# A change to a kernel

A Trainium2 kernel in raw Bass. Each change is traced through the code before it is run; then its result is given, and at the end why.

## The inputs

From the reference program:

~~~python
D_MODEL = 1024
BATCH = 1
SEQ = 256
DEPTH = 2
N_EVEN = (DEPTH + 1) // 2
N_ODD = DEPTH // 2
D_PLE = 256
D_FF = 2816
EPS = 1e-6
N_NORMS = 5
NEG_BIG = -1e30
F_MIN = 1e-6
LB_MAX = 0.999
A_HEADS = 8
A_HEAD_DIM = 64
A_WIDTH = A_HEADS * A_HEAD_DIM
A_CHUNK = 128
B_HEADS = 4
B_KEY_DIM = 128
B_VAL_DIM = 128
B_KW = B_HEADS * B_KEY_DIM
B_VW = B_HEADS * B_VAL_DIM
B_CHUNK = 64
EVEN_IN = 2 * A_WIDTH + 2 * B_KW + 2 * B_VW
EVEN_OUT = A_WIDTH + B_VW
C_HEADS = 8
C_NOPE = 128
C_ROPE = 64
C_V = 128
C_QK = C_NOPE + C_ROPE
Q_LORA = 384
KV_LORA = 256
ODD_IN = Q_LORA + KV_LORA + C_ROPE
ATTN_BLOCK = 128
ROPE_THETA = 10000.0
ATTN_SCALE = C_QK ** -0.5
DEPTH_2 = 1
ATTN_HEADS = 6
ATTN_HEAD_DIM = 64
ATTN_WIDTH = ATTN_HEADS * ATTN_HEAD_DIM
MOBA_BLOCK = 256
MOBA_TOPK = 3
MOBA_QUERY_CHUNK = 64
SSD_HEADS = 6
SSD_HEAD_DIM = 64
SSD_WIDTH = SSD_HEADS * SSD_HEAD_DIM
SSD_GROUPS = 2
SSD_STATE = 128
SSD_CONV = 4
SSD_CHUNK = 128
XBC_WIDTH = SSD_WIDTH + 2 * SSD_GROUPS * SSD_STATE
def setup_inputs(seed=0):
    out = dict(first_inputs(seed))
    for name, value in second_inputs(seed + 1).items():
        if name != "x":
            out[name + "_2"] = value
    return out
def setup_inputs(seed=0):
    import zlib
    import numpy as np
    out = dict(_drawn_inputs(seed))
    spreads = {}
    factors = {'gmlp_v_norm': 8.0,
     'gmlp_b_s': 8.0,
     'hgrn_out_norm': 8.0,
     'mla_q_a_norm': 8.0,
     'mla_kv_a_norm': 8.0,
     'mla_q_norm': 8.0,
     'mla_k_norm': 8.0,
     'conv_b_2': 7.12,
     'd_skip_2': 23.657,
     'ssd_norm_2': 15.111,
     'norm_ffn_2': 2.918,
     'norm_mix_2': 3.086,
     'dt_bias_2': 2.812,
     'a_log_2': 3.428,
     'pool_scale_2': 8.0}
    for name, (base, spread) in spreads.items():
        noise = np.random.default_rng([zlib.crc32(name.encode()), seed]).standard_normal(out[name].shape)
        drawn = base * np.exp(spread * noise) if base else spread * noise
        out[name] = __import__('jax').numpy.asarray(drawn.astype(out[name].dtype))
    for name, factor in factors.items():
        out[name] = (out[name] * factor).astype(out[name].dtype)
    return out
~~~

## The kernel

This version passes the check below. Parts that the changes do not touch are left out, as marked.

~~~python
import math
from contextlib import ExitStack
import concourse.bass as bass
from concourse import mybir
class Steps:
    def __init__(self, sem, names, calls=1):
        self.sem, self.names, self.calls, self.said = sem, names, calls, 0
    def after(self, name, call=0):
        return call * len(self.names) + self.names.index(name) + 1
    def done(self, instruction, name, call=0):
        self.said += 1
        assert self.said == self.after(name, call), (name, self.names[(self.said - 1) % len(self.names)])
        instruction.then_inc(self.sem, 1)
def build_block(nc, io, out):
    f32, f32r, i32 = mybir.dt.float32, mybir.dt.float32r, mybir.dt.int32
    ALU, ACT, AX = mybir.AluOpType, mybir.ActivationFunctionType, mybir.AxisListType
    P = 128
    T, D = io["x"].shape[1:]
    TT = T // P
    KT = D // P
    FF = io["ffn_w_gate"].shape[3]
    HC = 256
    NCH = FF // HC
# ... lines 24 to 30 stand in the diff
    base, total = [], 0
    for name in PLAN:
        base.append(total)
        total += SLOTS_OF[name]
    FEATURES_OF = {"ffn": [KT], "even": [KT, KT], "ple": [2, KT], "mla": [KT, 5, KT], "hybrid": [KT, KT]}
    features_base, banks_so_far, calls_so_far = [], 0, 0
    call_base, bank_base = [], []
# ... lines 38 to 44 left out
            calls_so_far += c > 0 and name == "even"
    GAINS, MIX2, FFN2, QA, KVA, BS, LB, QN, KN = 0, 80, 88, 96, 99, 101, 109, 113, 114
    ROWS_A = 115
    CONVW, CONVB, ROWS_B = 0, 28, 35
    with ExitStack() as stack:
        def sb(name, shape, dt=f32):
# ... lines 51 to 59 stand in the diff
        htl = sb("htl", [P, KT, T], f32r)
        silu_g = sb("silu_g", [P, TT, HC])
        prod = sb("prod", [P, TT, HC])
        prod_h = sb("prod_h", [P, 2, T], f32r)
        prod_l = sb("prod_l", [P, 2, T], f32r)
        r_diag = silu_g[:, 0, :].rearrange("p (t n) -> p t n", t=TT)
        ident = sb("ident", [P, P])
        rows_a = sb("rows_a", [P, P])
        rows_b = sb("rows_b", [P, P])
        cols = sb("cols", [P, ROWS_A])
        conv_cols = sb("conv_cols", [P, ROWS_B])
        r_row = sb("r_row", [P, T])
        ones = sb("ones", [P, P])
        mean_sq = sb("mean_sq", [P, TT])
        rstd = sb("rstd", [P, TT])
        minus_half = sb("minus_half", [P, 16])
        gain_row = sb("gain_row", [P, D])
        vnorm = sb("vnorm", [P, 512])
        onorm = sb("onorm", [P, 128])
        qk_norm = sb("qk_norm", [P, 2, 64])
        ssd_gain = sb("ssd_gain", [P, 384])
        pool_gain = sb("pool_gain", [P, 256])
        dt_bias = sb("dt_bias", [P, 6])
        a_log = sb("a_log", [P, 6])
        d_skip = sb("d_skip", [P, 6])
        inv_freq = sb("inv_freq", [P, 32])
        pos_i = sb("pos_i", [P, TT], i32)
        lb = sb("lb", [P, 3, 4])
        arena = sb("arena", [P, 20552])
# ... lines 89 to 91 left out
        raw_loaded = [sem(f"raw_loaded{r}") for r in range(RING)]
        high_ready = sem("high_ready")
        split_ready = sem("split_ready")
        weights_used = sem("weights_used")
# ... lines 96 to 111 left out
        silu_ready = sem("silu_ready")
        prod_ready = sem("prod_ready")
        prod_turned = sem("prod_turned")
        prod_high = sem("prod_high")
        prod_low = sem("prod_low")
# ... lines 117 to 121 left out
            def __init__(self, s):
                self.sem, self.n = s, 0
            def __call__(self, eng, instruction):
                self.n += 1
                instruction.then_inc(self.sem, 1)
                eng.wait_ge(self.sem, self.n)
# ... lines 128 to 134 stand in the diff
        def raw_view(n, k, w):
            return raw[:, n % RING, 0:k * w].rearrange("p (k n) -> p k n", k=k)
        width = [SLOT] * total
        for s, name in enumerate(PLAN):
            if name == "mla":
                width[base[s] + 2] = 8 * 192
# ... lines 141 to 146 left out
        def split_high(act, n):
            act.wait_ge(raw_loaded[n % RING], 32 * (n // RING + 1))
            if n >= RING:
                act.wait_ge(weights_used, n - RING + 1)
            nc.scalar.activation(wh[:, n % RING, 0:width[n]], raw[:, n % RING, 0:width[n]], ACT.Copy)\
              .then_inc(high_ready, 1)
        def split_low(dve, n):
            dve.wait_ge(high_ready, n + 1)
            nc.vector.tensor_tensor(wl[:, n % RING, 0:width[n]], raw[:, n % RING, 0:width[n]],
                                    wh[:, n % RING, 0:width[n]].bitcast(f32), ALU.subtract)\
              .then_inc(split_ready, 1)
        class Ahead:
            def __init__(self, split):
                self.split, self.n = split, 0
            def through(self, eng, n):
                while self.n <= min(n, total - 1):
                    self.split(eng, self.n)
                    self.n += 1
            def before(self, eng, n):
                self.through(eng, n + RING - 1)
        act_ahead, dve_ahead = Ahead(split_high), Ahead(split_low)
        def take_slot(pe, n):
            pe.wait_ge(split_ready, n + 1)
        def product(o, xh, xl, a, b, first, last):
            nc.tensor.matmul(o, xh, b, start=first, stop=False)
            nc.tensor.matmul(o, xh, a, start=False, stop=False)
            return nc.tensor.matmul(o, xl, a, start=False, stop=last)
        def by_rows(outs, k, n, kk, w, first, last, off=0, cols_n=None):
            c = cols_n or w
            a, b = wh[:, n % RING, kk * w + off:kk * w + off + c], wl[:, n % RING, kk * w + off:kk * w + off + c]
            for tt in range(TT):
                m = product(outs[tt], hth[:, k, tt * P:(tt + 1) * P], htl[:, k, tt * P:(tt + 1) * P], a, b, first, last)
            return m
        def by_columns(o, k, n, kk, w, off, first, last):
            c = kk * w + off
            a, b = wh[:, n % RING, c:c + P], wl[:, n % RING, c:c + P]
            nc.tensor.matmul(o, b, hth[:, k, :], start=first, stop=False)
            nc.tensor.matmul(o, a, hth[:, k, :], start=False, stop=False)
            return nc.tensor.matmul(o, a, htl[:, k, :], start=False, stop=last)
        def project_out(pe, s, c, n, by_halves=True, rest=None, order=(0, 1, 2, 3)):
            for j in range(4):
                take_slot(pe, n + j)
                turned_by(pe, s, c, j + 1)
                pieces = [(kk, half, tt) for kk in range(2) for half in range(2) for tt in range(TT)]
                if j == 3:
                    pieces.sort(key=lambda v: v[1] if by_halves else v[2])
                for i, (kk, half, tt) in enumerate(pieces):
                    k, at = 2 * order[j] + kk, kk * D + half * 512
                    m = product(bank(4 + 2 * tt + half), hth[:, k, tt * P:(tt + 1) * P], htl[:, k, tt * P:(tt + 1) * P],
                                wh[:, (n + j) % RING, at:at + 512], wl[:, (n + j) % RING, at:at + 512], j + kk == 0, j + kk == 4)
# ... lines 197 to 200 left out
                m.then_inc(weights_used, 1)
        def load_square(sp, n, w, order=(0, 1, 2, 3)):
            v = w.rearrange("(k p) n -> p k n", p=P)
            for s, b in enumerate(order):
                load_slot(sp, n + s, [(raw_view(n + s, 2, D)[:, j:j + 1, :], v[:, 2 * b + j:2 * b + j + 1, :])
                                      for j in range(2)])
        def load_columns(sp, n, w, c0, c):
            v = w.rearrange("(k p) n -> p k n", p=P)
            for s in range(2):
                load_slot(sp, n + s, [(raw_view(n + s, 4, c)[:, 2 * j:2 * j + 2, :],
                                       v[:, 4 * s + 2 * j:4 * s + 2 * j + 2, c0:c0 + c]) for j in range(2)])
        def rows_product(pe, n, outs, first_of=None, halfway=None):
            for half in range(2):
                take_slot(pe, n + half)
                for kk in range(4):
                    if first_of is not None and kk % 2 == 0:
                        turned_by(pe, first_of, 0, 2 * half + kk // 2 + 1)
                    m = by_rows(outs, 4 * half + kk, n + half, kk, 512, half + kk == 0, half + kk == 4)
                m.then_inc(weights_used, 1)
                if half == 0 and halfway is not None:
                    halfway()
        def columns_product(pe, n, outs, w, first_of=None):
            for half in range(2):
                take_slot(pe, n + half)
                for kk in range(4):
                    if first_of is not None and kk % 2 == 0:
                        turned_by(pe, first_of, 0, 2 * half + kk // 2 + 1)
                    for j, o in enumerate(outs):
                        m = by_columns(o, 4 * half + kk, n + half, kk, w, j * P, half + kk == 0, half + kk == 4)
                m.then_inc(weights_used, 1)
        def turn_bank(b, n_k, src, to):
            for k in range(2 * b, min(2 * b + 2, n_k)):
                for tt in range(TT):
                    at = (k % 2) * T + tt * P
                    m = nc.tensor.transpose(ps[:, to, at:at + P], src[:, tt, k * P:(k + 1) * P], ident[:, :])
            m.then_inc(turned, 1)
        def turn_x(pe, s, b, to):
# ... lines 238 to 241 left out
            turn_bank(b, KT, x, to)
        def turn_act(act, s, c, n_k, gain=None, banks=(0, 1, 2, 3), dst=None, part=None, order=(0, 1, 2, 3)):
            dst = hth if dst is None else dst
            for i in range(*(part or (0, (n_k + 1) // 2))):
                b = order[i]
                act.wait_ge(turned, bank_base[s][c] + i + 1)
                for k in range(2 * b, min(2 * b + 2, n_k)):
                    o = (k % 2) * T
                    g = 1.0 if gain is None else cols[:, gain + k:gain + k + 1]
                    m = nc.scalar.activation(dst[:, k, :], ps[:, banks[b], o:o + T], ACT.Copy, scale=g)
                m.then_inc(cols_high, 1)
        def turn_dve(dve, s, c, n_k, gain=None, banks=(0, 1, 2, 3), dst=None, dst_h=None, part=None, order=(0, 1, 2, 3)):
            dst = htl if dst is None else dst
            dst_h = hth if dst_h is None else dst_h
            for i in range(*(part or (0, (n_k + 1) // 2))):
                b = order[i]
                dve.wait_ge(cols_high, bank_base[s][c] + i + 1)
                for k in range(2 * b, min(2 * b + 2, n_k)):
                    o = (k % 2) * T
                    g = 1.0 if gain is None else cols[:, gain + k:gain + k + 1]
                    m = nc.vector.scalar_tensor_tensor(out=dst[:, k, :], in0=ps[:, banks[b], o:o + T], scalar=g,
                                                       in1=dst_h[:, k, :].bitcast(f32), op0=ALU.mult, op1=ALU.subtract)
# ... lines 264 to 266 left out
        def norm_act(act, s, gain, banks=(0, 1, 2, 3)):
            if gain is not None:
                turn_act(act, s, 0, KT, gain, banks, part=(0, 2))
                act_ahead.through(act, base[s] + 1)
# ... lines 271 to 284 left out
        def norm_dve(dve, s, gain, banks=(0, 1, 2, 3)):
            turn_dve(dve, s, 0, KT, gain, banks, part=(0, 2))
            dve_ahead.through(dve, base[s] + 1)
# ... lines 288 to 304 left out
        def add_result(dve, s, scale):
            dve_ahead.before(dve, base[s] + SLOTS_OF[PLAN[s]] - 1)
            for half in range(2):
                if half == 0:
                    dve.wait_ge(half_ready, len([p for p in PLAN[:s] if p != "ple"]) + 1)
                else:
                    dve.wait_ge(weights_used, base[s] + SLOTS_OF[PLAN[s]])
# ... lines 312 to 315 left out
        def ffn_load(sp, n, w_gate, w_up, w_down):
# ... lines 317 to 319 left out
            def gate_up(slot, half, c0):
                v = raw_view(slot, 4, 2 * HC)
                return [(v[:, :, 0:HC], g[:, 4 * half:4 * half + 4, bass.ds(c0, HC)]),
                        (v[:, :, HC:2 * HC], u[:, 4 * half:4 * half + 4, bass.ds(c0, HC)])]
            def down(slot, k0):
                v = raw_view(slot, 2, D)
# ... lines 326 to 337 stand in the diff
                m = by_rows([bank(b), bank(b + 1)], k, place, k % 4, 2 * HC, k == 0, k == KT - 1)
                if k % 4 == 3:
                    m.then_inc(weights_used, 1)
            def down(place, first, last, halfway=None):
                h, l = (last_h, last_l) if last else (prod_h, prod_l)
                pieces = [(kk, tt, half) for kk in range(2) for tt in range(TT) for half in range(2)]
                if last:
                    pieces.sort(key=lambda v: v[2])
                for i, (kk, tt, half) in enumerate(pieces):
                    at = kk * D + half * 512
                    m = product(bank(4 + 2 * tt + half), h[:, kk, tt * P:(tt + 1) * P], l[:, kk, tt * P:(tt + 1) * P],
                                wh[:, place % RING, at:at + 512], wl[:, place % RING, at:at + 512],
                                first and kk == 0, last and kk == 1)
                    if last and i == 3:
                        m.then_inc(half_ready, 1)
                    if halfway is not None and i == 3:
                        halfway()
                m.then_inc(weights_used, 1)
            def turn_product(b=2):
                for kk in range(2):
                    for tt in range(TT):
# ... lines 359 to 373 stand in the diff
            if s == 0:
                turn_x(pe, s, 2, FFN_BANKS[2])
                turn_x(pe, s, 3, FFN_BANKS[3])
            take_slot(pe, n)
            for b in range(4):
                turned_by(pe, s, 0, b + 1)
                if b == 2:
                    take_slot(pe, n + 1)
                for k in (2 * b, 2 * b + 1):
                    gate_up(n + b // 2, k)
# ... lines 384 to 386 left out
            for half in range(2):
                take_slot(pe, n + 2 + half)
                for kk in range(4):
                    gate_up(n + 2 + half, 4 * half + kk, 2)
                if half == 0:
                    pe.wait_ge(prod_ready, f * NCH + 1)
                    turn_product(0)
            pe.wait_ge(prod_low, f * NCH + 1)
            take_slot(pe, n + 4)
# ... lines 396 to 403 stand in the diff
            c = NCH - 1
            for half in range(2):
                take_slot(pe, n + 3 * c - 1 + half)
                for kk in range(4):
                    gate_up(n + 3 * c - 1 + half, 4 * half + kk)
            pe.wait_ge(prod_low, c + f * NCH)
            take_slot(pe, n + 3 * c + 1)
            down(n + 3 * c + 1, False, False, turn_last)
            pe.wait_ge(prod_low, (f + 1) * NCH)
# ... lines 413 to 488 stand in the diff
        last_h, last_l = hth[:, KT - 2:KT, :], htl[:, KT - 2:KT, :]
        FFN_GAIN = [GAINS, GAINS + 2 * KT, GAINS + 5 * KT, GAINS + 7 * KT, FFN2]
        fs = {s: PLAN[:s].count("ffn") for s in range(len(PLAN))}
        ple_gate = Steps(sem("ple_act"), ["sigmoid0", "sigmoid1", "squares0", "squares1"], 2)
        ple_vector = Steps(sem("ple_dve"), ["product0", "product1"], 2)
        ple_rstd = Steps(sem("ple_pool"), ["rstd0", "rstd1"], 2)
        p_loaded = sem("p_loaded")
        tile_ready = sem("tile_ready")
        p_rows = arena[:, 0:TT * HC].rearrange("p (t n) -> p t n", t=TT)
# ... lines 498 to 502 left out
        def ple_load(sp, s, l):
            n = base[s]
            v = io["ple_w_proj"][l].rearrange("(k p) n -> p k n", p=P)
            load_slot(sp, n, [(raw_view(n, 2, D)[:, j:j + 1, :], v[:, j:j + 1, :]) for j in range(2)])
            load_square(sp, n + 1, io["ple_w_gate"][l])
        PLE_BANKS = (4, 6, 5, 7)
        def ple_pe(pe, s, l):
# ... lines 510 to 516 left out
            for kk in range(2):
                for tt in range(TT):
                    for half in range(2):
                        c = kk * D + half * 512
                        m = product(bank(2 * tt + half), prod_h[:, kk, tt * P:(tt + 1) * P], prod_l[:, kk, tt * P:(tt + 1) * P],
                                    wh[:, n % RING, c:c + 512], wl[:, n % RING, c:c + 512], kk == 0, kk == 1)
            m.then_inc(weights_used, 1)
            turned_by(pe, s, 1, 4)
            project_out(pe, s, 1, n + 1, by_halves=False)
        def ple_act(act, s, l):
# ... lines 527 to 530 left out
            turn_act(act, s, 0, 2, dst=prod_h)
# ... lines 532 to 534 left out
            act_ahead.before(act, n + 4)
            for tt in range(TT):
                if tt == 0:
                    act.wait_ge(tile_ready, l + 1)
                else:
                    act.wait_ge(weights_used, n + 5)
# ... lines 541 to 553 left out
        def ple_dve(dve, s, l):
            n = base[s]
            turn_dve(dve, s, 0, 2, dst=prod_l, dst_h=prod_h)
            turn_dve(dve, s, 1, KT, GAINS + (5 * l + 3) * KT, PLE_BANKS)
            dve_ahead.before(dve, n + 4)
# ... lines 559 to 583 left out
        def scaled_rows(dst, b, func, w=512):
            for tt in range(TT):
                m = nc.scalar.activation(dst[:, tt, :], bank(b + tt, w), func, scale=rstd[:, tt:tt + 1])
# ... lines 587 to 625 left out
        EV_ACT = Steps(sem("even_act"), ["sigmoid", "log", "exp_km", "exp_mid", "exp_b", "exp_ke", "exp_gap", "exp_last", "v", "w_cols",
                                         "av", "u", "keys", "g", "o_copied", "o_squared"])
        EV_DVE = Steps(sem("even_dve"), ["f", "floor", "cum", "diff_mid", "diff_end", "diff_gap", "diff_last", "queries", "keys0",
                                         "decayed", "v_squares", "keys1", "v_normed", "gate", "states", "masked", "o_squares"])
# ... lines 630 to 641 left out
        def even_pe(pe, s):
            n = base[s]
            def scores(h):
                pe.wait_ge(EV_POOL.sem, EV_POOL.after("kd_zeros"))
                pe.wait_ge(EV_DVE.sem, EV_DVE.after(f"keys{h // 2}"))
# ... lines 647 to 659 left out
            pe.wait_ge(EV_DVE.sem, EV_DVE.after("f"))
            rows_product(pe, n + 4, [bank(4), bank(5)])
            pe.wait_ge(EV_POOL.sem, EV_POOL.after("w_masked"))
            pe.wait_ge(EV_DVE.sem, EV_DVE.after("queries"))
            for h in range(AH):
                m = nc.tensor.transpose(ps[:, 2 + h // 4, (h % 4) * P:(h % 4 + 1) * P], e_w[:, h, :], ident[:, :])
            EV_PE.done(m, "w_turned")
            rows_product(pe, n + 6, [bank(6), bank(7)])
# ... lines 668 to 673 stand in the diff
            EV_PE.done(m, "keys_turned")
            pe.wait_ge(EV_ACT.sem, EV_ACT.after("v"))
            rows_product(pe, n + 8, [bank(4), bank(5)])
            scores(2)
            pe.wait_ge(EV_ACT.sem, EV_ACT.after("av"))
            rows_product(pe, n + 10, [bank(6), bank(7)])
# ... lines 680 to 687 left out
            pe.wait_ge(EV_DVE.sem, EV_DVE.after("v_normed"))
# ... lines 689 to 693 left out
            pe.wait_ge(EV_DVE.sem, EV_DVE.after("masked"))
# ... lines 695 to 713 left out
        def even_act(act, s):
# ... lines 715 to 718 left out
            act_ahead.before(act, n + 1)
            act.wait_ge(EV_DVE.sem, EV_DVE.after("f"))
            EV_ACT.done(nc.scalar.activation(e_f, e_f, ACT.Sigmoid), "sigmoid")
            act_ahead.before(act, n + 2)
            act.wait_ge(EV_DVE.sem, EV_DVE.after("floor"))
            EV_ACT.done(nc.scalar.activation(e_last, e_f, ACT.Ln), "log")
            act_ahead.before(act, n + 3)
            act.wait_ge(EV_DVE.sem, EV_DVE.after("diff_mid"))
# ... lines 727 to 729 left out
            act.wait_ge(EV_DVE.sem, EV_DVE.after("diff_end"))
            EV_ACT.done(nc.scalar.activation(e_ke, e_ke, ACT.Exp), "exp_ke")
            act.wait_ge(EV_DVE.sem, EV_DVE.after("diff_gap"))
            EV_ACT.done(nc.scalar.activation(e_gap, e_gap, ACT.Exp), "exp_gap")
            act.wait_ge(EV_DVE.sem, EV_DVE.after("diff_last"))
            EV_ACT.done(nc.scalar.activation(e_last, e_last, ACT.Exp), "exp_last")
            act_ahead.before(act, n + 4)
            act_ahead.before(act, n + 5)
            rms(act, s)
            act.wait_ge(weights_used, n + 6)
            EV_ACT.done(scaled_rows(e_v, 4, ACT.Copy), "v")
            act.wait_ge(EV_PE.sem, EV_PE.after("w_turned"))
            EV_ACT.done(nc.scalar.activation(e_wt, ps[:, 2:4, :], ACT.Copy), "w_cols")
            act_ahead.before(act, n + 7)
            act.wait_ge(weights_used, n + 8)
            EV_ACT.done(scaled_rows(e_av, 6, ACT.Gelu_apprx_tanh), "av")
            act_ahead.before(act, n + 9)
            act.wait_ge(weights_used, n + 10)
            EV_ACT.done(scaled_rows(e_u, 4, ACT.Gelu_apprx_tanh), "u")
            act.wait_ge(EV_PE.sem, EV_PE.after("keys_turned"))
            EV_ACT.done(nc.scalar.activation(e_keys, ps[:, 1:3, :], ACT.Copy), "keys")
            act_ahead.before(act, n + 11)
            act.wait_ge(weights_used, n + 12)
            EV_ACT.done(scaled_rows(e_g, 6, ACT.Silu), "g")
            act.wait_ge(EV_PE.sem, EV_PE.after("o"))
            EV_ACT.done(nc.scalar.activation(e_o, ps[:, 6:8, :], ACT.Copy), "o_copied")
            act.wait_ge(EV_DVE.sem, EV_DVE.after("v_squares"))
# ... lines 757 to 759 left out
            act_ahead.before(act, n + 12)
            turn_act(act, s, 1, KT, part=(2, 4))
            act_ahead.before(act, n + 15)
        def even_pool(pool, s):
# ... lines 764 to 769 left out
            pool.wait_ge(EV_DVE.sem, EV_DVE.after("cum"))
# ... lines 771 to 776 left out
            pool.wait_ge(EV_DVE.sem, EV_DVE.after("v_squares"))
            pool_link(pool, nc.gpsimd.tensor_scalar(e_ss, e_ss, 1.0 / AD, EPS, ALU.mult, ALU.add))
            EV_POOL.done(nc.gpsimd.tensor_tensor(e_rs, e_ss, minus_half[:, 0:16], ALU.pow), "v_rstd")
            pool.wait_ge(EV_DVE.sem, EV_DVE.after("o_squares"))
            pool_link(pool, nc.gpsimd.tensor_scalar(e_os, e_os, 1.0 / P, EPS, ALU.mult, ALU.add))
            EV_POOL.done(nc.gpsimd.tensor_tensor(e_or, e_os, minus_half[:, 0:8], ALU.pow), "o_rstd")
        def even_dve(dve, s):
# ... lines 784 to 786 left out
            dve_ahead.before(dve, n + 1)
            rms_row(dve, 0, 0)
            dve.wait_ge(weights_used, n + 2)
            EV_DVE.done(nc.vector.tensor_tensor(e_f, ps[:, 4:8, 0:T], repeated(r_row[:, :], 1, H), ALU.mult), "f")
# ... lines 791 to 795 left out
            EV_DVE.done(nc.vector.tensor_scalar(e_f, e_f, 1e-6, None, ALU.max), "floor")
            dve_ahead.before(dve, n + 2)
            dve.wait_ge(EV_ACT.sem, EV_ACT.after("log"))
            dve.wait_ge(EV_POOL.sem, EV_POOL.after("reset"))
            EV_DVE.done(nc.vector.tensor_tensor_scan(flat(e_b), e_reset, flat(e_last), 0.0, ALU.mult, ALU.add), "cum")
            dve.wait_ge(EV_DVE.sem, EV_DVE.after("cum"))
            b8 = flat(e_b).rearrange("p (c s) -> p c s", s=SB)
            mid = repeated(b8[:, :, SB // 2 - 1], 2, SB)
            EV_DVE.done(nc.vector.tensor_tensor(flat(e_mid).rearrange("p (c s) -> p c s", s=SB), b8, mid, ALU.subtract), "diff_mid")
            end = repeated(b8[:, :, SB - 1], 2, SB)
            EV_DVE.done(nc.vector.tensor_tensor(e_ke.rearrange("p (c s) -> p c s", s=SB), end, b8, ALU.subtract), "diff_end")
            EV_DVE.done(nc.vector.tensor_tensor(e_gap, repeated(middles, 3, NB), repeated(ends, 2, NB), ALU.subtract), "diff_gap")
            b64 = flat(e_b).rearrange("p (c s) -> p c s", s=BC)
            EV_DVE.done(nc.vector.tensor_tensor(flat(e_last).rearrange("p (c s) -> p c s", s=BC), repeated(lasts, 2, BC), b64,
                                                ALU.subtract), "diff_last")
            dve_ahead.before(dve, n + 3)
# ... lines 812 to 819 left out
            dve.wait_ge(weights_used, n + 4)
            nc.vector.tensor_tensor(e_q0, e_q0, ps[:, 0:4, 0:T], ALU.mult)
            EV_DVE.done(nc.vector.tensor_tensor(e_qm, e_mid, ps[:, 0:4, 0:T], ALU.mult), "queries")
            def keys(pair):
# ... lines 824 to 835 left out
                EV_DVE.done(m, f"keys{pair}")
            dve_ahead.before(dve, n + 4)
            keys(0)
            dve.wait_ge(EV_ACT.sem, EV_ACT.after("exp_last"))
            EV_DVE.done(nc.vector.tensor_tensor(e_last, e_last, e_k, ALU.mult), "decayed")
            dve_ahead.before(dve, n + 7)
            dve.wait_ge(EV_ACT.sem, EV_ACT.after("av"))
            dve_link(dve, nc.vector.tensor_tensor(e_sq, e_av.rearrange("p t n -> p (t n)"), e_av.rearrange("p t n -> p (t n)"), ALU.mult))
            EV_DVE.done(nc.vector.tensor_reduce(e_ss, e_sq.rearrange("p (n d) -> p n d", d=AD), AX.X, ALU.add), "v_squares")
# ... lines 845 to 848 left out
            EV_DVE.done(nc.vector.tensor_tensor(e_av, e_av, repeated(vnorm[:, :], 1, TT), ALU.mult), "v_normed")
            dve_ahead.before(dve, n + 9)
            dve_ahead.before(dve, n + 11)
            dve.wait_ge(EV_ACT.sem, EV_ACT.after("g"))
            g8 = e_g.rearrange("p t n -> p (t n)").rearrange("p (n d) -> p n d", d=P)
            EV_DVE.done(nc.vector.tensor_tensor(g8, g8, repeated(onorm[:, :], 1, 8), ALU.mult), "gate")
# ... lines 855 to 863 left out
            EV_DVE.done(m, "states")
            dve.wait_ge(EV_POOL.sem, EV_POOL.after("zeros"))
            EV_DVE.done(nc.vector.copy_predicated(e_scores, e_mask.bitcast(i32), bank(0).rearrange("p (n t) -> p n t", t=BC)), "masked")
# ... lines 867 to 873 left out
            dve_ahead.before(dve, n + 12)
            dve.wait_ge(EV_ACT.sem, EV_ACT.after("o_copied"))
            dve.wait_ge(EV_DVE.sem, EV_DVE.after("gate"))
            dve_link(dve, nc.vector.tensor_tensor(e_o, e_o, e_g, ALU.mult))
            dve.wait_ge(EV_ACT.sem, EV_ACT.after("o_squared"))
            EV_DVE.done(nc.vector.tensor_reduce(e_os, e_sq.rearrange("p (n d) -> p n d", d=P), AX.X, ALU.add), "o_squares")
# ... lines 880 to 886 left out
        class Attention:
# ... lines 888 to 930 left out
            def act(self, act):
# ... lines 932 to 938 left out
                for h in range(self.heads):
                    act.wait_ge(self.pe_done.sem, self.pe_done.after(f"turned{h}"))
                    self.act_done.done(nc.scalar.activation(self.probs_t[h % 2], bank(6 + h % 2, 3 * P), ACT.Copy), f"columns{h}")
# ... lines 942 to 1018 left out
        def mla_load(sp, s):
# ... lines 1020 to 1022 left out
            load_slot(sp, n + 2, [(raw_view(n + 2, 8, 192)[:, 4 * j:4 * j + 4, :], v[:, 4 * j:4 * j + 4, 512:704]) for j in range(2)])
            v = io["mla_w_kv_b"][0].rearrange("(k p) n -> p k n", p=P)
            for c in range(2):
                load_slot(sp, n + 3 + c, [(raw_view(n + 3 + c, 2, D)[:, j:j + 1, :], v[:, j:j + 1, c * D:(c + 1) * D])
                                          for j in range(2)])
            v = io["mla_w_q_b"][0].rearrange("(k p) n -> p k n", p=P)
            for c in range(3):
                load_slot(sp, n + 5 + c, [(raw_view(n + 5 + c, 3, 512)[:, a:b, :], v[:, a:b, c * 512:(c + 1) * 512])
# ... lines 1031 to 1033 left out
        def mla_pe(pe, s):
# ... lines 1035 to 1041 left out
            m.then_inc(weights_used, 1)
# ... lines 1043 to 1048 left out
            for c in range(2):
# ... lines 1050 to 1055 left out
                m.then_inc(weights_used, 1)
            for c in range(3):
# ... lines 1058 to 1064 left out
                m.then_inc(weights_used, 1)
            def turn(src, first_bank):
                for h in range(MH):
                    for tt in range(TT):
                        at = (h % 2) * T + tt * P
                        m = nc.tensor.transpose(ps[:, first_bank + h // 2, at:at + P], src[:, tt, h, 0:NOPE], ident[:, :])
                return m
            def turn_rope(src, first_bank):
                for h in range(MH // 2):
                    for tt in range(TT):
                        at = (h % 2) * T + tt * P
                        m = nc.tensor.transpose(ps[:, first_bank + h // 2, at:at + P],
                                                src[:, tt, 2 * h:2 * h + 2, :].rearrange("p h d -> p (h d)"), ident[:, :])
# ... lines 1078 to 1101 left out
        def mla_act(act, s):
# ... lines 1103 to 1107 left out
            act_ahead.before(act, n + 1)
            act.wait_ge(weights_used, n + 2)
            ML_ACT.done(scaled_rows(m_c[:, :, 0:512], 4, ACT.Copy), "c0")
            act_ahead.before(act, n + 2)
            act.wait_ge(weights_used, n + 3)
            scaled_rows(m_c[:, :, 512:640], 6, ACT.Copy, 128)
            for tt in range(TT):
                m = nc.scalar.activation(m_kr[:, tt, :], ps[:, 6 + tt, 128:192], ACT.Copy, scale=rstd[:, tt:tt + 1])
# ... lines 1116 to 1124 left out
            act_ahead.before(act, n + 3)
            act.wait_ge(weights_used, n + 4)
            kv = ps[:, 4:8, :].rearrange("p b n -> p (b n)").rearrange("p (t h d) -> p t h d", t=TT, h=4)
            for dst, part in ((m_k, slice(0, NOPE)), (m_v, slice(NOPE, 2 * NOPE))):
                for tt in range(TT):
                    m = nc.scalar.activation(dst[:, tt, 0:4, :], kv[:, tt, :, part], ACT.Copy, scale=m_crs[:, TT + tt:TT + tt + 1])
# ... lines 1131 to 1133 left out
            act_ahead.before(act, n + 4)
# ... lines 1135 to 1137 left out
            for c in range(3):
                act_ahead.before(act, n + 5 + c)
                act.wait_ge(weights_used, n + 6 + c)
                o = slice(c * 512, (c + 1) * 512)
                for tt in range(TT):
                    m = nc.scalar.activation(q[:, tt, o], bank(Q_BANKS[c] + tt), ACT.Copy, scale=m_crs[:, tt:tt + 1])
# ... lines 1144 to 1178 left out
        def mla_dve(dve, s):
# ... lines 1180 to 1230 left out
            dve.wait_ge(weights_used, n + 5)
# ... lines 1232 to 1315 left out
        def hybrid_pe(pe, s):
# ... lines 1317 to 1323 left out
            for half in range(2):
# ... lines 1325 to 1327 left out
                m.then_inc(weights_used, 1)
# ... lines 1329 to 1406 left out
        def hybrid_act(act, s):
# ... lines 1408 to 1412 left out
            act.wait_ge(weights_used, n + 6)
# ... lines 1414 to 1422 left out
            act.wait_ge(weights_used, n + 8)
# ... lines 1424 to 1432 left out
            act.wait_ge(weights_used, n + 10)
# ... lines 1434 to 1439 left out
            act.wait_ge(weights_used, n + 12)
# ... lines 1441 to 1475 left out
        def hybrid_dve(dve, s):
# ... lines 1477 to 1497 left out
            dve.wait_ge(weights_used, n + 2)
# ... lines 1499 to 1504 left out
            dve.wait_ge(weights_used, n + 4)
# ... lines 1506 to 1521 left out
            src = h_p
            for g in range(4):
                dst, w = h_sum[g % 2], 2 ** g
# ... lines 1525 to 1529 left out
                src = dst
# ... lines 1531 to 1621 left out
        def load_rows(q, which):
            for dst, at, v in which:
                q.dma_start(dst[at:at + v.shape[0], :], v).then_inc(rows_loaded, 16)
        def load_repeated(q):
            q.dma_start(pos_i[:, :], io["positions"].rearrange("o (t p) -> p (o t)", p=P),
                        allow_slow_non_contiguous=True).then_inc(params_loaded, 16)
            for dst, v in ((vnorm[:, :], io["gmlp_v_norm"].rearrange("o h d -> o (h d)")), (onorm[:, :], io["hgrn_out_norm"]),
# ... lines 1629 to 1631 left out
                q.dma_start(dst, v.partition_broadcast(P)).then_inc(params_loaded, 16)
# ... lines 1633 to 1690 left out
        def _(act):
            load_rows(act, PARAM_ROWS[0:6])
            act.wait_ge(cols_turned, 1)
            nc.scalar.activation(cols[:, :], ps[:, 3, 0:ROWS_A], ACT.Copy).then_inc(cols_ready, 1)
            nc.scalar.activation(conv_cols[:, :], ps[:, 3, P:P + ROWS_B], ACT.Copy).then_inc(cols_ready, 1)
# ... lines 1696 to 1715 left out
        def _(dve):
            dve.wait_ge(cols_ready, 2)
            dve.wait_ge(consts_ready, 2)
            nc.vector.tensor_tensor(lb[:, 0, :], cols[:, LB:LB + 4], cols[:, LB:LB + 4], ALU.subtract).then_inc(lb_steps, 1)
# ... lines 1720 to 1776 left out
~~~

## The check

Each version is built for the chip and then run in the instruction-level simulator with its race detector on. The run must end, and the outputs must be finite and agree with the reference within bounds. A version can fail by a data race, a semaphore race, a deadlock, NaN or inf, wrong values, a read of memory that it has not written, or a refusal by the build. The simulator fills memory that was never written with NaN and refuses most reads of bytes that still belong to an earlier tile.

## Change 1, to the kernel above

~~~diff
--- before.py
+++ after.py
@@ -24,7 +24,9 @@
     EPS = 1e-6
     assert T == 256 and D == 1024 and FF % HC == 0
     SLOT = 2048
-    RING = 3
+    RING = 4
+    LEAD = RING - 3
+    UNROLL = 4
     FFN_SLOTS = 3 * NCH
     PLAN = ["ffn", "even", "ffn", "ple", "ffn", "mla", "ffn", "ple", "hybrid", "ffn"]
     SLOTS_OF = {"ffn": FFN_SLOTS, "even": 16, "ple": 5, "mla": 12, "hybrid": 16}
@@ -51,9 +53,10 @@
             return stack.enter_context(nc.sbuf_tensor(name, shape, dt))
         def sem(name):
             return stack.enter_context(nc.semaphore(name))
-        raw = sb("raw", [P, RING, SLOT])
+        with nc.sbuf_tensor("raw", [P, RING, SLOT], f32) as raw:
+            pass
+        wl = sb("wl", [P, RING, SLOT], f32r)
         wh = sb("wh", [P, RING, SLOT], f32r)
-        wl = sb("wl", [P, RING, SLOT], f32r)
         x = sb("x_rows", [P, TT, D])
         xn = sb("xn", [P, TT, D])
         hth = sb("hth", [P, KT, T], f32r)
@@ -128,7 +131,7 @@
         act_link, dve_link, pool_link = Chain(act_chain), Chain(dve_chain), Chain(pool_chain)
         def load_slot(sp, n, pieces):
             if n >= RING:
-                sp.wait_ge(split_ready, n - RING + 1)
+                sp.wait_ge(weights_used, n - RING + 1)
             assert len(pieces) == 2
             for dst, src in pieces:
                 sp.dma_start(dst, src).then_inc(raw_loaded[n % RING], 16)
@@ -326,12 +329,17 @@
                 return [(v[:, j:j + 1, :], d[:, bass.ds(k0 + j, 1), :]) for j in range(2)]
             for j in range(2):
                 load_slot(sp, n + j, gate_up(n + j, j, 0))
-            with sp.Fori(0, NCH - 1) as i:
+            for i in range(2):
                 for j in range(3):
-                    sp.wait_ge(split_ready, i * 3 + (n + 2 + j - RING + 1))
-                    pieces = gate_up(n + 2 + j, j, i * HC + HC) if j < 2 else down(n + 4, i * 2)
-                    for dst, src in pieces:
-                        sp.dma_start(dst, src).then_inc(raw_loaded[(n + 2 + j) % RING], 16)
+                    load_slot(sp, n + 2 + 3 * i + j, gate_up(n + 2 + 3 * i + j, j, i * HC + HC) if j < 2 else down(n + 4 + 3 * i, i * 2))
+            with sp.Fori(0, (NCH - 3) // UNROLL) as it:
+                for i in range(2, 2 + UNROLL):
+                    for j in range(3):
+                        m = n + 2 + 3 * i + j
+                        sp.wait_ge(weights_used, it * (3 * UNROLL) + (m - RING + 1))
+                        pieces = gate_up(m, j, it * (UNROLL * HC) + (i + 1) * HC) if j < 2 else down(m, it * (2 * UNROLL) + 2 * i)
+                        for dst, src in pieces:
+                            sp.dma_start(dst, src).then_inc(raw_loaded[m % RING], 16)
             load_slot(sp, n + FFN_SLOTS - 1, down(n + FFN_SLOTS - 1, 2 * (NCH - 1)))
         def ffn_pe(pe, n, s, f):
             def gate_up(place, k, b=0):
@@ -359,15 +367,16 @@
                         at = kk * T + tt * P
                         m = nc.tensor.transpose(ps[:, b, at:at + P], prod[:, tt, kk * P:(kk + 1) * P], ident[:, :])
                 m.then_inc(prod_turned, 1)
-            def chunk(c, first):
+            def chunk(it, c):
                 for half in range(2):
-                    pe.wait_ge(split_ready, c * 3 + (n + half))
+                    m = n + 3 * c - 1 + half
+                    pe.wait_ge(split_ready, it * (3 * UNROLL) + (m + 1))
                     for kk in range(4):
-                        gate_up(n + 2 + half, 4 * half + kk)
-                pe.wait_ge(prod_low, c + f * NCH)
-                pe.wait_ge(split_ready, c * 3 + (n + 2))
-                down(n + 4, first, False)
-                pe.wait_ge(prod_ready, c + (f * NCH + 1))
+                        gate_up(m, 4 * half + kk)
+                pe.wait_ge(prod_low, it * UNROLL + (c + f * NCH))
+                pe.wait_ge(split_ready, it * (3 * UNROLL) + (n + 3 * c + 2))
+                down(n + 3 * c + 1, False, False)
+                pe.wait_ge(prod_ready, it * UNROLL + (c + f * NCH + 1))
                 turn_product()
             turn_x(pe, s, 0, FFN_BANKS[0])
             turn_x(pe, s, 1, FFN_BANKS[1])
@@ -396,8 +405,9 @@
             down(n + 4, True, False)
             pe.wait_ge(prod_ready, f * NCH + 2)
             turn_product()
-            with pe.Fori(2, NCH - 1) as c:
-                chunk(c, False)
+            with pe.Fori(0, (NCH - 3) // UNROLL) as it:
+                for c in range(2, 2 + UNROLL):
+                    chunk(it, c)
             def turn_last():
                 pe.wait_ge(prod_ready, (f + 1) * NCH)
                 turn_product()
@@ -413,76 +423,76 @@
             take_slot(pe, n + FFN_SLOTS - 1)
             down(n + FFN_SLOTS - 1, False, True)
         def ffn_act(act, n, s, f):
-            def silu(used, b=0):
-                act.wait_ge(weights_used, used)
+            def silu(c, b=0, it=0):
+                act.wait_ge(weights_used, it * (3 * UNROLL) + (n + 3 * c + (1 if c else 2)))
                 for tt in range(TT):
                     nc.scalar.activation(silu_g[:, tt, :], ps[:, b + tt, 0:HC], ACT.Silu, scale=rstd[:, tt:tt + 1]).then_inc(silu_ready, 1)
-            def high(c, b=2, to=prod_h):
-                act.wait_ge(prod_turned, c + (f * NCH + 1))
+            def high(c, b=2, to=prod_h, it=0):
+                act.wait_ge(prod_turned, it * UNROLL + (c + f * NCH + 1))
                 nc.scalar.activation(to[:, :, :], bank(b).rearrange("p (k t) -> p k t", k=2), ACT.Copy)\
                   .then_inc(prod_high, 1)
-            def split(c, j):
-                r = (n + j) % RING
-                act.wait_ge(raw_loaded[r], c * 32 + 32 * ((n + j) // RING + 1))
-                act.wait_ge(weights_used, c * 3 + (n + j - RING + 1))
-                nc.scalar.activation(wh[:, r, :], raw[:, r, :], ACT.Copy).then_inc(high_ready, 1)
+            def split(it, m):
+                act.wait_ge(raw_loaded[m % RING], it * (32 * 3 * UNROLL // RING) + 32 * (m // RING + 1))
+                act.wait_ge(weights_used, it * (3 * UNROLL) + (m - RING + 1))
+                nc.scalar.activation(wh[:, m % RING, :], raw[:, m % RING, :], ACT.Copy).then_inc(high_ready, 1)
             norm_act(act, s, FFN_GAIN[f], FFN_BANKS)
-            act_ahead.through(act, n + 3)
+            act_ahead.through(act, n + 3 + LEAD)
             rms(act, s)
-            silu(n + 2)
-            act_ahead.through(act, n + 4)
+            silu(0)
+            act_ahead.through(act, n + 4 + LEAD)
             high(0, 0)
-            act_ahead.through(act, n + 5)
-            silu(n + 4, 2)
-            act_ahead.through(act, n + 6)
+            act_ahead.through(act, n + 5 + LEAD)
+            silu(1, 2)
+            act_ahead.through(act, n + 6 + LEAD)
             high(1)
-            with act.Fori(2, NCH - 1) as c:
-                split(c, 1)
-                split(c, 2)
-                silu(c * 3 + (n + 1))
-                split(c, 3)
-                high(c)
+            with act.Fori(0, (NCH - 3) // UNROLL) as it:
+                for c in range(2, 2 + UNROLL):
+                    split(it, n + 3 * c + 1 + LEAD)
+                    split(it, n + 3 * c + 2 + LEAD)
+                    silu(c, it=it)
+                    split(it, n + 3 * c + 3 + LEAD)
+                    high(c, it=it)
             act_ahead.n += 3 * (NCH - 3)
-            act_ahead.through(act, n + FFN_SLOTS - 1)
-            silu(n + 3 * (NCH - 1) + 1)
-            act_ahead.through(act, n + FFN_SLOTS)
+            act_ahead.through(act, n + FFN_SLOTS - 1 + LEAD)
+            silu(NCH - 1)
+            act_ahead.through(act, n + FFN_SLOTS + LEAD)
             high(NCH - 1, to=last_h)
             act_ahead.before(act, n + FFN_SLOTS - 1)
         def ffn_dve(dve, n, s, f):
-            def multiply(c, b=0):
+            def multiply(c, b=0, it=0):
                 for tt in range(TT):
-                    dve.wait_ge(silu_ready, c * TT + (f * NCH * TT + tt + 1))
+                    dve.wait_ge(silu_ready, it * (TT * UNROLL) + (c * TT + f * NCH * TT + tt + 1))
                     m = nc.vector.scalar_tensor_tensor(out=prod[:, tt, :], in0=ps[:, b + tt, HC:2 * HC], scalar=rstd[:, tt:tt + 1],
                                                        in1=silu_g[:, tt, :], op0=ALU.mult, op1=ALU.mult)
                 m.then_inc(prod_ready, 1)
-            def low(c, b=2, to=prod_l, high=prod_h):
-                dve.wait_ge(prod_high, c + (f * NCH + 1))
+            def low(c, b=2, to=prod_l, high=prod_h, it=0):
+                dve.wait_ge(prod_high, it * UNROLL + (c + f * NCH + 1))
                 nc.vector.tensor_tensor(to[:, :, :], bank(b).rearrange("p (k t) -> p k t", k=2),
                                         high[:, :, :].bitcast(f32), ALU.subtract).then_inc(prod_low, 1)
-            def split(c, j):
-                r = (n + j) % RING
-                dve.wait_ge(high_ready, c * 3 + (n + j + 1))
-                nc.vector.tensor_tensor(wl[:, r, :], raw[:, r, :], wh[:, r, :].bitcast(f32), ALU.subtract)\
+            def split(it, m):
+                dve.wait_ge(high_ready, it * (3 * UNROLL) + (m + 1))
+                nc.vector.tensor_tensor(wl[:, m % RING, :], raw[:, m % RING, :], wh[:, m % RING, :].bitcast(f32), ALU.subtract)\
                   .then_inc(split_ready, 1)
             norm_dve(dve, s, FFN_GAIN[f], FFN_BANKS)
-            dve_ahead.through(dve, n + 3)
+            dve_ahead.through(dve, n + 3 + LEAD)
             multiply(0)
-            dve_ahead.through(dve, n + 4)
+            dve_ahead.through(dve, n + 4 + LEAD)
             low(0, 0)
-            dve_ahead.through(dve, n + 5)
+            dve_ahead.through(dve, n + 5 + LEAD)
             multiply(1, 2)
-            dve_ahead.through(dve, n + 6)
+            dve_ahead.through(dve, n + 6 + LEAD)
             low(1)
-            with dve.Fori(2, NCH - 1) as c:
-                split(c, 1)
-                split(c, 2)
-                multiply(c)
-                split(c, 3)
-                low(c)
+            with dve.Fori(0, (NCH - 3) // UNROLL) as it:
+                for c in range(2, 2 + UNROLL):
+                    split(it, n + 3 * c + 1 + LEAD)
+                    split(it, n + 3 * c + 2 + LEAD)
+                    multiply(c, it=it)
+                    split(it, n + 3 * c + 3 + LEAD)
+                    low(c, it=it)
             dve_ahead.n += 3 * (NCH - 3)
-            dve_ahead.through(dve, n + FFN_SLOTS - 1)
+            dve_ahead.through(dve, n + FFN_SLOTS - 1 + LEAD)
             multiply(NCH - 1)
-            dve_ahead.through(dve, n + FFN_SLOTS)
+            dve_ahead.through(dve, n + FFN_SLOTS + LEAD)
             low(NCH - 1, to=last_l, high=last_h)
             add_result(dve, s, 0.5 if f < 4 else 1.0)
         FFN_BANKS = (2, 3, 4, 6)
@@ -668,6 +678,7 @@
             scores(0)
             scores(1)
             pe.wait_ge(EV_ACT.sem, EV_ACT.after("w_cols"))
+            pe.wait_ge(EV_DVE.sem, EV_DVE.after("decayed"))
             for tt in range(TT):
                 for h in range(H):
                     m = nc.tensor.transpose(ps[:, 1 + tt, h * P:(h + 1) * P], e_last[:, h, tt * P:(tt + 1) * P], ident[:, :])
~~~

### Trace

1. Hunks in order.
- Constants: `RING` 3 to 4, `LEAD` = 1, `UNROLL` = 4.
- Allocation: `raw` is opened and closed before `wl`, so `raw` and `wl` are meant to share bytes. `wh` follows.
- `load_slot`: the wait moves from `split_ready` to `weights_used`.
- `ffn_load`: trips i = 0, 1 are unrolled, then a runtime loop by 4.
- `ffn_pe`: `chunk(it, c)` with slot m, by 4.
- `ffn_act` and `ffn_dve`: `silu`, `high`, `multiply`, `low`, `split` take `it`; every `through` gains `LEAD`.
- `even_pe`: a new wait for `decayed` before the `e_last` transposes.

2. Space. A slot is 2048 × 4 = 8192 bytes. Formerly 3 buffers × 3 slots = 72 KiB; now 2 × 4 = 64 KiB if the bytes are shared. Growth is negative. Both shapes are `[P, RING, SLOT]` with 4-byte elements, and `wl` is the next allocation after the freed `raw`, so slot r of one lies on slot r of the other. The context manager is described as deallocating on exit; exact placement is the builder's.

3. Does the in-place split destroy data? `split_high(n)` reads `raw` into `wh` and raises `high_ready`. `split_low(n)` waits `high_ready` n+1, then writes `wl = raw - wh` onto its own input, same element order. An fp32 `tensor_tensor` runs in 1× mode by the Trainium skill's VectorE page, with no two-port halves, so each element is read before its own write. ACT's read precedes that write through `high_ready`. Both operands are SBUF and start at partition 0.

4. Can a DMA overwrite a live low part? Load m now waits `weights_used` ≥ m-3, meaning slot m-4 has been multiplied. Slot 4 waits 1, slot 5 waits 2. PE took slot m-4 after `split_ready`, so DVE's write and ACT's read are also behind. `weights_used` is attached to the matmul, and the skill's TensorE page says matmuls complete in program order. The old `split_ready` wait would have been wrong here; it is replaced in both `load_slot` and the loop.

5. `raw_loaded`: two DMAs of 16 make 32 per use. Use k+1 of a ring slot is issued after use k was awaited, split and multiplied, so increments of two loads never mix under one wait.

6. FFN counts. `NCH` = 2816/256 = 11, `FFN_SLOTS` = 33. `(NCH - 3)//UNROLL` = 2, and c covers 2..5 and 6..9, as `Fori(2, 10)` did. One trip moves 12 slots, and 12 % 4 = 0, so a static `m % RING` stays right. Each ring slot gets 3 loads per trip: 96 = 32*12//4.

7. Loads. i = 0, 1 fill n+2..n+7. The loop begins at m = n+8, waits n+5, and reads columns from 3*256. Second trip, i = 5, j = 2: slot n+19+12 = n+31, k0 = 8+10 = 18. The tail loads n+32 with k0 = 20. Nothing is missed or doubled.

8. PE. `chunk(0,2)`: slots n+5, n+6 wait n+6, n+7; down on n+7 waits n+8. `chunk(1,5)`: c = 9 effectively, slots n+26+12 = n+28+10 = n+38? Correction in the next step.

9. n+3*5-1 = n+14, plus 12 gives n+26, which is 3*9-1. Its waits are n+27 and n+28, and down on n+28 waits n+29. The last chunk takes n+29, n+30, then n+31 and n+32. `prod_low` and `prod_ready` move by 4 per trip and match.

10. ACT and DVE ahead. Before the loop `through(n+7)`; c = 2 splits n+8, n+9, n+10; c = 9 splits n+29, n+30, n+31. `n` goes from n+8 to n+32, as `+= 24` says. `split(n+8)` waits `weights_used` n+5, while the old `split(n+7)` also waited n+5. `silu(0)` waits n+2, `silu(1)` n+4, `silu(2)` n+7, the old values. No new cycle inside the FFN.

11. Which orders came only from DVE's split order? For c ≥ 2, slot n+3c was formerly split after `multiply(c-1)` and now before it. May `silu(c)` overwrite `silu_g`, or PE overwrite banks 0 and 1, under `multiply(c-1)`? PE ends chunk c-1 with a wait on `prod_ready` for that multiply, before its next gate matmul, and `silu(c)` waits on those matmuls. For c = 1, PE waits `prod_ready` f*NCH+1 before slot n+3, which `silu(1)` needs. `prod` is protected because the transposes precede the next gate matmuls. Bank 2 is protected by the `prod_low` wait.

12. The same question in `even`. DVE's `before(n+4)` formerly reached n+6 and now n+7, so slot n+7 no longer implies `decayed`. The transposes of `e_last` would race with that write; `pe.wait_ge(EV_DVE.sem, EV_DVE.after("decayed"))` closes it. Past `keys0`, for which `scores(0)` already waits, DVE reaches `decayed` needing `exp_last` only, so the wait can be met.

13. ACT's `av` waits n+8, so it may now write `e_av` before `keys0` and `decayed` finish. It is ordered after `queries` through `w_turned`. Whether `e_av` shares arena bytes with `e_k` or `e_last` is in left-out lines. `u` and `keys` follow `keys_turned`, hence `decayed`. `g` needs slot n+11, which DVE still splits after `v_normed` via `before(n+9)`.

14. Other sublayers. `before(n)` reaches n+3 and requires `weights_used` n, the same count as before. In `ple`, load n+4 now needs slot n multiplied, hence the p rows present; the queue and place of the p rows' DMA are left out. Most of `mla` and `hybrid`, and their DVE waits, are left out too.

15. Weighing. No printed line gives a fault, and every count agrees. The riskiest new access is the DMA and in-place write on the shared bytes, closed by `sp.wait_ge(weights_used, n - RING + 1)` and the `high_ready` wait. What remains is a lost implicit order, such as `e_av`, which would appear as a data race; next an SP ordering deadlock around the p rows. A pass is forecast.

Verdict before the run: it passes the check (chance of passing: 66 in 100).

### Result

The version passed the check. It also gave the right result on a Trainium2 chip.

## Why change 1 passed

A near version failed with a data race:

~~~text
RaceCondition: Single-core race (core 0)
READ(arena) without proper synchronization with prior op WRITE(arena) which is DVE instruction #131, but this READ is only synchronized with DVE instructions through #130.
Prior Instruction I-3077 : DVE TensorTensor wait:S[even_act]>=8 out=[dt.float32@arena_set+5120:[[20552, 128], [1, 1024]]] in=[dt.float32@arena_set+5120:[[20552, 128], [1, 1024]], dt.float32@arena_set+1024:[[20552, 128], [1, 1024]]] op=AluOpType.mult  update:S[even_dve]++1
[cut]
~~~

From that version to this one:

~~~diff
--- before.py
+++ after.py
@@ -679,4 +679,5 @@
             scores(1)
             pe.wait_ge(EV_ACT.sem, EV_ACT.after("w_cols"))
+            pe.wait_ge(EV_DVE.sem, EV_DVE.after("decayed"))
             for tt in range(TT):
                 for h in range(H):
~~~

The easiest place to break is in `even_pe`, far from the rewritten loops. `before` splits through `n + RING - 1`. With `RING = 3`, DVE's `dve_ahead.before(dve, n + 4)` reached slot n+6. Slot n+7 came from `before(dve, n + 7)`, issued after `decayed`. `rows_product(pe, n + 6, ...)` takes n+7, so its wait for `split_ready` n+8 also ordered PE after `decayed`.

With `RING = 4` the earlier call already splits n+7, before `keys(0)` and `decayed`. `scores(0)` and `scores(1)` wait only as far as `keys0`. The transposes could then read `e_last` while DVE multiplies it in place. `pe.wait_ge(EV_DVE.sem, EV_DVE.after("decayed"))` restores the order.

The near version lacks just that line. Its message names the write: a DVE multiply waiting `S[even_act]>=8` (`exp_last` is the eighth name), in place on 1024 elements, which is `e_last` times `e_k`. The reader is synchronized only through #130, and the write is #131. The reader's own line is cut; likely it is the `e_last` transpose. The rule comes from code and message: a wait on a split orders only the DVE work issued before that split.

The shared `raw` and `wl` bytes are kept safe by the `weights_used` wait in `load_slot` and in the loop of `ffn_load`, and by `high_ready`.

The trace in hindsight. The forecast was right. Step 12 decided it: it derived the move from n+6 to n+7, named the lost order on `decayed` and quoted the closing line. Step 15 nevertheless ranked the shared `raw`/`wl` bytes as riskiest, though the near version broke at step 12's place.

Step 8 is false at "slots n+26+12 = n+28+10 = n+38?": `chunk(1, 5)` starts at n+14+12 = n+26. Step 9 corrects it.

Step 2 rested on the builder's placement. Step 13 (`e_av` in the arena) and step 14 (the p rows, much of `mla` and `hybrid`) rested on left-out lines. The pass shows no race or deadlock there in the simulator, and the chip run gave the right result; neither prints the addresses.

To carry over. When a ring of slots is deepened and the splits run further ahead, list for each consumer which producer steps its slot wait used to cover only because of the split's place in that engine's order, and give each lost order between conflicting accesses that no other wait covers an explicit wait.
